# A change to a kernel

A Trainium2 kernel in raw Bass. Each change is traced through the code before it is run; then its result is given, and at the end why.

## The inputs

From the reference program:

~~~python
D_MODEL = 1024
BATCH = 1
SEQ = 1024
DEPTH = 1
CHUNK = 64
D_RNN = 1280
N_LRU_BLOCKS = 16
LRU_BLOCK = D_RNN // N_LRU_BLOCKS
CONV_WIDTH = 4
LRU_C = 8.0
N_HEADS = 16
N_KV_HEADS = 4
HEAD_DIM = 64
Q_GROUP = N_HEADS // N_KV_HEADS
WINDOW = 128
WINDOW_CHUNKS = WINDOW // CHUNK
D_ATTN = N_HEADS * HEAD_DIM
D_KV = N_KV_HEADS * HEAD_DIM
D_FF = ((-(-8 * D_MODEL // 3)) + 255) // 256 * 256
RMS_EPS = 1e-6
IN_SPLITS = [D_RNN, D_RNN, D_ATTN, D_KV, D_KV, D_MODEL, D_MODEL]
D_IN = sum(IN_SPLITS)
kernel_name = "hybrid_rglru_swa_sink_alibi_sandwich"
_drawn_inputs = setup_inputs
def setup_inputs(seed: int = 0) -> dict:
    key = jax.random.key(seed)
    ks = jax.random.split(key, 24)
    f32 = jnp.float32
    L = DEPTH
    def nrm(k, shape, fan_in):
        return jax.random.normal(k, shape, f32) * (fan_in ** -0.5)
    def gain(k, shape):
        return 1.0 + 0.05 * jax.random.normal(k, shape, f32)
    u = jax.random.uniform(ks[9], (L, D_RNN), f32, 0.9, 0.999)
    a0 = u ** (1.0 / LRU_C)
    lru_lambda = jnp.log(a0) - jnp.log1p(-a0)
    return {
        "x": jax.random.normal(ks[0], (BATCH, SEQ, D_MODEL), f32),
        "norm_pre_mix": gain(ks[1], (L, D_MODEL)),
        "w_in": nrm(ks[2], (L, D_MODEL, D_IN), D_MODEL),
        "conv_w": nrm(ks[3], (L, CONV_WIDTH, D_RNN), CONV_WIDTH),
        "conv_b": 0.02 * jax.random.normal(ks[4], (L, D_RNN), f32),
        "w_rg": nrm(ks[5], (L, N_LRU_BLOCKS, LRU_BLOCK, LRU_BLOCK), LRU_BLOCK),
        "b_rg": 0.02 * jax.random.normal(ks[6], (L, D_RNN), f32),
        "w_ig": nrm(ks[7], (L, N_LRU_BLOCKS, LRU_BLOCK, LRU_BLOCK), LRU_BLOCK),
        "b_ig": 0.02 * jax.random.normal(ks[8], (L, D_RNN), f32),
        "lru_lambda": lru_lambda,
        "attn_sinks": 0.5 * jax.random.normal(ks[10], (L, N_HEADS), f32),
        "w_lru_br": nrm(ks[11], (L, D_RNN, D_MODEL), D_RNN),
        "w_attn_br": nrm(ks[12], (L, D_ATTN, D_MODEL), D_ATTN),
        "b_gate": 0.02 * jax.random.normal(ks[13], (L, 2 * D_MODEL), f32),
        "w_out": nrm(ks[14], (L, D_MODEL, D_MODEL), D_MODEL),
        "norm_post_mix": gain(ks[15], (L, D_MODEL)),
        "norm_pre_ffn": gain(ks[16], (L, D_MODEL)),
        "w_ffn_gate": nrm(ks[17], (L, D_MODEL, D_FF), D_MODEL),
        "w_ffn_up": nrm(ks[18], (L, D_MODEL, D_FF), D_MODEL),
        "w_ffn_down": nrm(ks[19], (L, D_FF, D_MODEL), D_FF),
        "norm_post_ffn": gain(ks[20], (L, D_MODEL)),
    }
def setup_inputs(seed=0):
    import zlib
    import numpy as np
    out = dict(_drawn_inputs(seed))
    spreads = {}
    factors = {'b_rg': 8.0, 'b_ig': 8.0, 'b_gate': 8.0}
    for name, (base, spread) in spreads.items():
        noise = np.random.default_rng([zlib.crc32(name.encode()), seed]).standard_normal(out[name].shape)
        drawn = base * np.exp(spread * noise) if base else spread * noise
        out[name] = __import__('jax').numpy.asarray(drawn.astype(out[name].dtype))
    for name, factor in factors.items():
        out[name] = (out[name] * factor).astype(out[name].dtype)
    return out
~~~

## The kernel

This version passes the check below. Parts that the changes do not touch are left out, as marked.

~~~python
from contextlib import ExitStack
import numpy as np
import concourse.bass as bass
from concourse import mybir
F32 = mybir.dt.float32
F32R = mybir.dt.float32r
ACT = mybir.ActivationFunctionType
ALU = mybir.AluOpType
AX_X = mybir.AxisListType.X
P = 128
D = 1024
KD = D // P
SEQ = 1024
T = 512
HALVES = SEQ // T
D_RNN = 1280
KR = D_RNN // P
N_BLK = 16
BLK = D_RNN // N_BLK
TAPS = 4
# ... lines 21 to 28 left out
EPS = 1e-6
LRU_C = 8.0
MASKED = -1e30
RING = 4
CAP = 4 * P
# ... lines 34 to 41 stand in the diff
F_STEP = UNIT + UNIT
DOWN = [4, 4, 4, 4, 3, 3]
MIX_STAGES = [("head", L_HEAD, 2), ("step", L_STEP, 2), ("tail", L_TAIL, 1), ("v", V_BLOCKS, 1),
              ("q", UNIT, KD), ("a", A_STEP, KD), ("b", B_STEP, KD), ("o", UNIT, KD)]
FFN_STAGES = [("f", F_STEP, KF), ("d", DOWN, KD)]
def stage_bases(stages, base):
    out = {}
    for name, sizes, groups in stages:
        out[name] = base
        base += len(sizes) * groups
    return out, base
BASE = []
# ... lines 54 to 61 left out
PARAMS = {}
# ... lines 63 to 66 left out
    PARAMS[_name] = _at
    _at += _w
N_PARAMS = _at
WARM_UP = 24
PREP_STEPS = 17
DVE_LAST = 5
HALVED = PARAMS["b_rg"]
def build(nc, x_d, par_d, alibi_d, eye_d, w_d, x1_d, out_d):
    with ExitStack() as ctx:
        cursor = [0]
        def at(name, shape, dt, offset=None):
            size = 4 * int(np.prod(shape[1:]))
            size = (size + 31) // 32 * 32
            if offset is None:
                offset = cursor[0]
                cursor[0] += size
            return nc.alloc_sbuf_tensor_at(name, shape, dt, offset=offset + sbuf0)
        def sem(name):
            return ctx.enter_context(nc.semaphore(name))
        sbuf0 = (nc.sbuf_base + 31) // 32 * 32
        w_raw = at("w_raw", [P, RING, CAP], F32)
        w_hi = at("w_hi", [P, RING, CAP], F32R)
        w_lo = at("w_lo", [P, RING, CAP], F32R)
        par = at("par", [P, N_PARAMS], F32)
        half_b = at("half_b", [P, N_PARAMS - HALVED], F32)
        sp = at("sp", [P, 4, KR], F32)
        sp2 = at("sp2", [P, KR], F32)
        ones = at("ones", [P, P], F32)
        ones_r = at("ones_r", [P, P], F32R)
        eye = at("eye", [P, P], F32)
        alibi = at("alibi", [P, 8, 2 * CH], F32)
        u_carry = at("u_carry", [P, KR, TAPS - 1], F32)
        h_carry = at("h_carry", [P, KR], F32)
        dev = at("dev", [P, T // P], F32)
        stat = at("stat", [P, 6, 8], F32)
        acc = at("acc", [P, T], F32)
# ... lines 103 to 107 left out
        rstd_b = at("rstd_b", [P, T], F32)
# ... lines 109 to 114 left out
        reg_h = cursor[0]
        h_hi = at("h_hi", [P, KD, T], F32R)
        x1_all = at("x1_all", [P, KD, T], F32, reg_h)
        h_lo = at("h_lo", [P, KD, T], F32R)
        rows = at("rows", [P, KD, T], F32)
# ... lines 120 to 125 stand in the diff
        q_hi = at("q_hi", [P, KD // 2, 2 * T], F32R)
        q_lo = at("q_lo", [P, KD // 2, 2 * T], F32R)
        uc_hi = at("uc_hi", [P, 4, T], F32R, reg_c)
        uc_lo = at("uc_lo", [P, 4, T], F32R, reg_c + 16 * T)
        uc = at("uc", [P, 4, T], F32, reg_c + 32 * T)
        gy = at("gy", [P, 4, T], F32, reg_c + 48 * T)
# ... lines 132 to 139 left out
        u_raw = at("u_raw", [P, TAPS - 1 + T], F32, reg_p + 16 * T)
# ... lines 141 to 144 left out
        g_s = at("g_s", [P, T], F32)
        f_hi = at("f_hi", [P, KF, T], F32R, reg_b)
        f_lo = at("f_lo", [P, KF, T], F32R, reg_b + 4 * KF * T)
        assert reg_b + 8 * KF * T <= cursor[0]
        assert sbuf0 + cursor[0] <= nc.sbuf_usable_end, (sbuf0 + cursor[0], nc.sbuf_usable_end)
# ... lines 150 to 161 stand in the diff
        xs_loaded = [sem(f"xs_loaded{i}") for i in range(2)]
        x1_stored, out_stored = sem("x1_stored"), sem("out_stored")
        w_hi_made, w_lo_made = sem("w_hi_made"), sem("w_lo_made")
        blocks_done = sem("blocks_done")
        prep_act, prep_dve, zeroed = sem("prep_act"), sem("prep_dve"), sem("zeroed")
        squared, summed, stat_mm, dev_made, rstd_made = (
            sem("squared"), sem("summed"), sem("stat_mm"), sem("dev_made"), sem("rstd_made"))
        acc_hi_made, acc_lo_made = sem("acc_hi_made"), sem("acc_lo_made")
        table_in = sem("table_in")
        summed_0 = sem("summed_0")
        diag_made, spread, rstd_copied = sem("diag_made"), sem("spread"), sem("rstd_copied")
        normed, h_hi_made, h_lo_made = sem("normed"), sem("h_hi_made"), sem("h_lo_made")
        u_ctx, u_copied, tap0, taps, uc_hi_made, uc_lo_made = (
            sem("u_ctx"), sem("u_copied"), sem("tap0"), sem("taps"), sem("uc_hi_made"),
            sem("uc_lo_made"))
        r_made, i_made, th_made, exp_made, root_made, a_made, gelu_made, lru_hi_made = (
            sem("r_made"), sem("i_made"), sem("th_made"), sem("exp_made"), sem("root_made"),
            sem("a_made"), sem("gelu_made"), sem("lru_hi_made"))
        iu_made, loss_made, amp_made, b_made, scanned, h_kept, lru_made, lru_lo_made = (
            sem("iu_made"), sem("loss_made"), sem("amp_made"), sem("b_made"), sem("scanned"),
# ... lines 182 to 195 left out
        row_out = sem("row_out")
# ... lines 197 to 201 left out
        def wait_pos(eng, s, value):
            if not isinstance(value, int) or value > 0:
                eng.wait_ge(s, value)
        def own_wait(eng):
            eng.sem_inc(waits_closed, 1)
        def col(name, t, n=1):
            return par[:, bass.ds(t + PARAMS[name], n)]
# ... lines 209 to 216 left out
        def rd(ap):
            return ap.bitcast(F32)
        def sum_base(n):
            return (KD + 1) * (n - 1)
        def acc_hi_of(n):
            return acc_hi_b if n in (1, 3, 5) else acc_hi_a
        def rstd_of(n):
            return rstd_b if n in (1, 3, 5) else rstd_a
# ... lines 225 to 254 stand in the diff
                stream(FFN_STAGES, BASE[h])
        @block.gpsimd
        def _(pool):
            nc.gpsimd.memset(ones[:], 1.0).then_inc(zeroed, 1)
            nc.gpsimd.memset(u_carry[:], 0.0).then_inc(zeroed, 1)
            nc.gpsimd.memset(h_carry[:], 0.0).then_inc(zeroed, 1)
            nc.gpsimd.memset(rd(k_hi[:, :, 0:CH]), 0.0).then_inc(zeroed, 1)
            nc.gpsimd.memset(rd(k_lo[:, :, 0:CH]), 0.0).then_inc(zeroed, 1)
            nc.gpsimd.memset(rd(v_hl[0:CH, 0, :, :]), 0.0).then_inc(zeroed, 1)
            def split(sizes, n, turn):
                for b, size in enumerate(sizes):
                    s, w = b % RING, slice(0, size * P)
                    pool.wait_ge(w_loaded[s], (turn + b // RING + 1) * 16)
                    wait_pos(pool, blocks_done, n + b - RING + 1)
                    own_wait(pool)
                    nc.gpsimd.tensor_scalar(w_hi[:, s, w], w_raw[:, s, w], 1.0, 0.0,
                                            ALU.mult, ALU.add).then_inc(w_hi_made, 1)
                    pool.wait_ge(w_hi_made, n + b + 1)
                    nc.gpsimd.tensor_tensor(w_lo[:, s, w], w_raw[:, s, w], rd(w_hi[:, s, w]),
                                            ALU.subtract).then_inc(w_lo_made, 1)
            def stream(stages, bases):
                for name, sizes, groups in stages:
                    per = 1 if len(sizes) % RING == 0 else 2
                    sizes2, base = sizes * per, bases[name]
                    n_it = groups // per
                    first = 1 if base == 0 else 0
# ... lines 281 to 303 left out
        def _(pe):
            mm = nc.tensor.matmul
            def project(bank, n, slot, sizes, hi, lo, ready=None, tiles=None, inner=None,
                        inner_at=0):
                total, k = sum(sizes), 0
                out = ps[:, bank, :] if isinstance(bank, int) else ps[:, bass.ds(bank, 1), :]
                for b, size in enumerate(sizes):
                    pe.wait_ge(w_lo_made, n + b + 1)
                    s = (slot + b) % RING
                    for q in range(size):
                        if ready:
                            pe.wait_ge(ready[0], ready[1] + k + 1)
                        w = slice(q * P, (q + 1) * P)
                        kk = tiles[k] if tiles else k
                        if hi is q_hi:
                            x_hi, x_lo = q_tile(hi, kk // 2, kk % 2), q_tile(lo, kk // 2, kk % 2)
                        elif isinstance(kk, int):
                            x_hi, x_lo = hi[:, kk, :], lo[:, kk, :]
                        else:
                            x_hi, x_lo = hi[:, bass.ds(kk, 1), :], lo[:, bass.ds(kk, 1), :]
                        mm(out, w_hi[:, s, w], x_hi, start=(k == 0), stop=False)
                        mm(out, w_hi[:, s, w], x_lo, start=False, stop=False)
                        last = mm(out, w_lo[:, s, w], x_hi, start=False,
                                  stop=(k == total - 1))
                        k += 1
# ... lines 329 to 337 stand in the diff
            def spread_rstd(done):
                pe.wait_ge(diag_made, done)
                mm(ps[:, BK_RSTD, :], ones[:], rstd_a[:], start=True, stop=True).then_inc(spread, 1)
            def stat_sum(n):
# ... lines 342 to 344 left out
                wait_pos(pe, biased, NCH * min((n + 1) // 2, HALVES))
                mm(ps[:, BK_STAT, :], ones_r[:], acc_hi_of(n)[:], start=True, stop=False)
                mm(ps[:, BK_STAT, :], ones_r[:], acc_lo[:], start=False, stop=True).then_inc(stat_mm, 1)
            def gates(h, j, n, size, slot, q, first=None):
# ... lines 349 to 392 stand in the diff
                project(BK_K[0], n, 0, UNIT, h_hi, h_lo)
                gates(h, 8, n + 2, 3, 2, 0)
                pe.wait_ge(u_copied, 2 * KR * (h + 1))
                project(BK_K[1], n + 4, 0, UNIT, h_hi, h_lo)
                gates(h, 9, n + 6, 2, 2, 1)
                pe.wait_ge(gelu_made, KR * (h + 1))
                pe.wait_ge(dev_made, 3 if h else 1)
                for b in range(4):
                    pe.wait_ge(w_lo_made, n_v + b + 1)
                    for m in range(4):
                        out = ps[:, BK_V[m], 0:D_KV]
                        for q in range(2):
# ... lines 405 to 409 left out
                            last = mm(out, h_hi[:, k, t], w_lo[:, b, w], start=False, stop=(k == KD - 1))
                    last.then_inc(blocks_done, 1)
# ... lines 412 to 420 left out
            def scores(h, c):
# ... lines 422 to 426 left out
                for p in range(PAIRS):
                    for b in range(2):
# ... lines 429 to 432 left out
                        last = mm(out, q_lo[:, t, cq], kd_hi[:, p, :, :], start=False, stop=True)
                last.then_inc(qk_done, 1)
            def turn_probs(h, c):
# ... lines 436 to 438 left out
                for i in range(8):
                    last = nc.tensor.transpose(ps[:, BK_PT + i // 4, (i % 4) * P:(i % 4 + 1) * P],
                                               prob[:, i, :], eye[:])
                last.then_inc(pt_done, 1)
            def weigh_values(h, c):
# ... lines 444 to 446 left out
                for half in range(2):
                    for p in range(PAIRS):
# ... lines 449 to 452 left out
                        last = mm(out, v, pt_lo[:, t, :], start=False, stop=True)
# ... lines 454 to 483 left out
            def attn_branch(h):
                base = BASE[h]["b"]
# ... lines 486 to 507 left out
            def ffn_up(h):
                base = BASE[h]["f"]
                for t in range(2):
                    if t == 0:
                        pe.wait_ge(row_out, 2 * (KD * (1 + h) + 1))
                    else:
                        pe.wait_ge(silu_made, KF * h + t)
                    project(0, base + 4 * t, 0, UNIT, h_hi, h_lo,
                            (h_lo_made, KD * (2 + h)) if t == 0 else None)
                    if t == 0:
                        pe.wait_ge(row_out, 2 * (KD * (1 + h) + 2))
                    else:
                        pe.wait_ge(f_made, KF * h + t)
                    project(1, base + 4 * t + 2, 2, UNIT, h_hi, h_lo)
                stat_sum(6 if h else 4)
                with pe.Fori(2, KF) as t:
                    pe.wait_ge(silu_made, t + KF * h)
                    project(0, t * 4 + base, 0, UNIT, h_hi, h_lo)
                    pe.wait_ge(f_made, t + KF * h)
                    project(1, t * 4 + (base + 2), 2, UNIT, h_hi, h_lo)
# ... lines 528 to 540 stand in the diff
                          (attn_part, KD * (h + 1)), (mg_lo_made, KD * h, 2 + 2 * h))
            for h in range(HALVES):
                ffn_up(h)
                if h == 0:
                    stat_sum(5)
# ... lines 546 to 548 left out
            pe.wait_ge(row_out, 2 * KD * 4 - 2)
            narrow_sum(acc, True, False)
            pe.wait_ge(row_out, 2 * KD * 4 - 1)
            narrow_sum(sq, False, True)
            spread_rstd(2)
        @block.scalar
        def _(act):
            fn = nc.scalar.activation
            def load_xs(s, t, src):
                act.dma_start(xs[:, t % 2, :], src[t]).then_inc(xs_loaded[t % 2], 16)
            def deviation(n):
                act.wait_ge(stat_mm, n + 1)
                fn(rstd_of(n)[:], ps[:, BK_STAT, :], ACT.Sqrt, bias=eps_ap, scale=1.0 / D)\
                    .then_inc(dev_made, 1)
# ... lines 563 to 571 stand in the diff
                fn(sq[:], src, ACT.Square).then_inc(squared, 1)
# ... lines 573 to 578 stand in the diff
                wait_pos(act, taps, J * 3)
                own_wait(act)
                fn(u_raw[:, 0:TAPS - 1], u_carry[:, bass.ds(j, 1), :], ACT.Copy).then_inc(u_ctx, 1)
                fn(u_raw[:, TAPS - 1:], ps[:, bank, :], ACT.Copy).then_inc(u_copied, 1)
                act.wait_ge(u_ctx, J + 1)
                own_wait(act)
                fn(u_carry[:, bass.ds(j, 1), :], ps[:, bank, T - TAPS + 1:T], ACT.Copy)\
                    .then_inc(u_copied, 1)
                act.wait_ge(u_copied, J * 2 + 1)
                own_wait(act)
                fn(uc[:, q, :], u_raw[:, 0:T], ACT.Identity, bias=col("conv_b", j),
                   scale=col("conv_w", j)).then_inc(tap0, 1)
            def conv_hi(h, j, q):
                act.wait_ge(taps, (j + KR * h) * 3 + 3)
                fn(uc_hi[:, q, :], uc[:, q, :], ACT.Copy).then_inc(uc_hi_made, 1)
            def gate_fns(h, j, n):
                J = j + KR * h
                act.wait_ge(blocks_done, n + 2)
                own_wait(act)
                fn(g_r[:], ps[:, 4, :], ACT.Tanh, bias=half_col("b_rg", j), scale=0.5)\
                    .then_inc(r_made, 1)
                fn(g_i[:], ps[:, 5, :], ACT.Tanh, bias=half_col("b_ig", j), scale=0.5)\
                    .then_inc(i_made, 1)
                act.wait_ge(r_made, J + 1)
                own_wait(act)
                fn(g_a[:], g_r[:], ACT.Exp, bias=sp[:, 0, bass.ds(j, 1)],
                   scale=sp[:, 0, bass.ds(j, 1)]).then_inc(exp_made, 1)
                fn(g_r[:], g_r[:], ACT.Tanh, bias=sp2[:, bass.ds(j, 1)],
                   scale=sp2[:, bass.ds(j, 1)]).then_inc(th_made, 1)
            def gate_root(h, j):
                J = j + KR * h
                act.wait_ge(th_made, J + 1)
                fn(g_s[:], g_r[:], ACT.Sqrt).then_inc(root_made, 1)
            def gelu(h, j, done, q, bank=2):
                J = j + KR * h
                act.wait_ge(blocks_done, done)
                fn(gy[:, q, :], ps[:, bank, :], ACT.Gelu_apprx_tanh).then_inc(gelu_made, 1)
            def decay(h, j):
                act.wait_ge(amp_made, j + KR * h + 1)
                act.wait_ge(loss_made, j + KR * h + 1)
                fn(g_a[:], g_r[:], ACT.Identity, bias=one_ap, scale=-1.0).then_inc(a_made, 1)
            def lru_out_hi(h, j):
                act.wait_ge(lru_made, j + KR * h + 1)
                own_wait(act)
                fn(lru_hi[:, bass.ds(j, 1), :], g_h[:], ACT.Copy).then_inc(lru_hi_made, 1)
# ... lines 624 to 639 stand in the diff
                for j in range(2, KR):
                    n = 6 * (j - 2) + BASE[h]["step"]
# ... lines 642 to 652 stand in the diff
                for half in range(2):
                    r = slice(64 * half, 64 * half + 64)
                    fn(kd_hi[r, :, half, :], rd(k_hi[r, :, bass.ds(c * CH, 2 * CH)]), ACT.Copy)\
                        .then_inc(kd_hi_made, 1)
            def shift_v(h):
                act.wait_ge(v_hi_made, 4 * h + 2)
                fn(v_hi[CH:P, 0:NCH:2], rd(v_hi[0:CH, 1:NCH + 1:2]), ACT.Copy)\
                    .then_inc(v_hi_made, 1)
                fn(v_hi[0:CH, 2:NCH + 1:2], rd(v_hi[CH:P, 1:NCH + 1:2]), ACT.Copy)\
                    .then_inc(v_hi_made, 1)
            def kvq(h):
                n, n_q = BASE[h]["tail"], BASE[h]["q"]
                if h:
                    act.wait_ge(pv_done, NCH)
                    fn(k_hi[:, :, 0:CH], rd(k_hi[:, :, T:T + CH]), ACT.Copy).then_inc(kept_hi, 1)
                    fn(v_hi[0:CH, 0], rd(v_hi[0:CH, NCH]), ACT.Copy).then_inc(kept_hi, 1)
# ... lines 669 to 708 left out
            def attention(h):
# ... lines 710 to 715 left out
                def gate(c, C):
# ... lines 717 to 719 left out
                    fn(xs[:, 0, :], ps[:, 0, :], ACT.Tanh, bias=half_col("b_gate_lru", c),
                       scale=0.5).then_inc(ga_made, 1)
# ... lines 722 to 753 left out
            def attn_branch(h):
                def tile(c, C):
# ... lines 756 to 759 left out
                    fn(tmp[:, 0, :], ps[:, 0, :], ACT.Tanh, bias=half_col("b_gate_attn", c),
                       scale=0.5).then_inc(gb_made, 1)
# ... lines 762 to 769 left out
            def row_tile(n, t, done):
                act.wait_ge(blocks_done, done)
                bank = ps[:, bass.ds(t, 1), :]
# ... lines 773 to 795 left out
            def load_one(src, t, q):
                own_wait(act)
                act.dma_start(xs[:, q, :], src[bass.ds(t, 1), :, :]
                              .rearrange("o p t -> (o p) t")).then_inc(xs_loaded[q], 16)
            def x1_out(h, t):
                act.wait_ge(added, t + (KD * h + 1))
                own_wait(act)
                act.dma_start(x1_d[h][bass.ds(t, 1), :, :].rearrange("o p t -> (o p) t"),
                              rows[:, bass.ds(t, 1), :].rearrange("p o t -> p (o t)"))\
                    .then_inc(x1_stored, 16)
                act.wait_ge(summed, t + (sum_base(3 + 2 * h) + 1))
# ... lines 807 to 819 stand in the diff
                recurrent(h)
                kvq(h)
                attention(h)
                attn_branch(h)
# ... lines 824 to 829 left out
            for h in range(HALVES):
                def tile(t, F):
                    act.wait_ge(blocks_done, t * 4 + (BASE[h]["f"] + 2))
                    if isinstance(t, int) and t == 0:
                        act.wait_ge(h_lo_made, KD * (3 + h))
# ... lines 835 to 888 left out
        def _(dve):
            tt, ts, stt = nc.vector.tensor_tensor, nc.vector.tensor_scalar, nc.vector.scalar_tensor_tensor
# ... lines 891 to 905 left out
            def normalise(k, gain, rstd, src, loaded):
                for t in range(KD):
                    dve.wait_ge(*loaded(t))
                    if t >= 2:
                        dve.wait_ge(h_lo_made, KD * k + t - 1)
# ... lines 911 to 915 left out
            def norm_lo(k, t):
                dve.wait_ge(normed, KD * k + t + 1)
                dve.wait_ge(h_hi_made, KD * k + t + 1)
                tt(h_lo[:, t, :], tmp[:, t % 2, :], rd(h_hi[:, t, :]), ALU.subtract)\
                    .then_inc(h_lo_made, 1)
            def xs_at(s):
                return lambda t: (xs_loaded[t % 2], 16 * (4 * s + t // 2 + 1))
            def conv(h, j, q):
                J = j + KR * h
                dve.wait_ge(tap0, J + 1)
                for k in range(1, TAPS):
                    if k > 1:
# ... lines 928 to 933 stand in the diff
                tt(uc_lo[:, q, :], uc[:, q, :], rd(uc_hi[:, q, :]), ALU.subtract)\
                    .then_inc(uc_lo_made, 1)
            def recurrence(h, j, q):
                J = j + KR * h
                dve.wait_ge(i_made, J + 1)
                stt(g_i[:], g_i[:], 1.0, uc[:, q, :], ALU.add, ALU.mult).then_inc(iu_made, 1)
                dve.wait_ge(exp_made, J + 1)
                dve.wait_ge(root_made, J + 1)
                stt(g_r[:], g_a[:], 1.0, g_r[:], ALU.add, ALU.mult).then_inc(loss_made, 1)
                stt(g_s[:], g_a[:], 1.0, g_s[:], ALU.add, ALU.mult).then_inc(amp_made, 1)
                dve.wait_ge(amp_made, J + 1)
                dve.wait_ge(iu_made, J + 1)
                stt(g_i[:], g_s[:], 0.5, g_i[:], ALU.mult, ALU.mult).then_inc(b_made, 1)
                dve.wait_ge(b_made, J + 1)
                dve.wait_ge(a_made, J + 1)
                nc.vector.tensor_tensor_scan(g_h[:], g_a[:], g_i[:], h_carry[:, bass.ds(j, 1)],
                                             ALU.mult, ALU.add).then_inc(scanned, 1)
                dve.wait_ge(scanned, J + 1)
                own_wait(dve)
                nc.vector.tensor_copy(h_carry[:, bass.ds(j, 1)], g_h[:, T - 1:T]).then_inc(h_kept, 1)
                dve.wait_ge(gelu_made, J + 1)
                dve.wait_ge(h_kept, J + 1)
                tt(g_h[:], g_h[:], gy[:, q, :], ALU.mult).then_inc(lru_made, 1)
            def lru_out_lo(h, j):
                J = j + KR * h
                dve.wait_ge(lru_hi_made, J + 1)
                dve.wait_ge(lru_made, J + 1)
                tt(lru_lo[:, bass.ds(j, 1), :], g_h[:], rd(lru_hi[:, bass.ds(j, 1), :]), ALU.subtract)\
# ... lines 962 to 974 stand in the diff
                        r = slice(64 * half, 64 * half + 64)
                        nc.vector.memset(rd(kd[r, :, 1 - half, :]), 0.0).then_inc(kd_zeroed, 1)
                for j in range(2, KR):
                    conv(h, j, j % 4)
# ... lines 979 to 989 left out
            def kvq(h):
                if h:
                    dve.wait_ge(pv_done, NCH)
                    nc.vector.tensor_copy(k_lo[:, :, 0:CH], rd(k_lo[:, :, T:T + CH])).then_inc(kept_lo, 1)
                    nc.vector.tensor_copy(v_lo[0:CH, 0], rd(v_lo[0:CH, NCH])).then_inc(kept_lo, 1)
# ... lines 995 to 1105 left out
            def rows_in(n, r0, between):
# ... lines 1107 to 1110 left out
                with dve.Fori(2, KD - (n == 7)) as t:
                    add_square(n, t, (row_out, t * 2 + (2 * r0 + 1)))
                if n != 7:
                    split_acc(n)
            def add_norm(n, gain, a0, s, it, q):
                c = it * 2 + q
                stt(rows[:, bass.ds(c, 1), :], rows[:, bass.ds(c, 1), :], col(gain, c), rstd_of(n)[:],
                    ALU.mult, ALU.mult).then_inc(scaled, 1)
                dve.wait_ge(scaled, c + (a0 + 1))
                dve.wait_ge(xs_loaded[q], it * 16 + (64 * s + 16))
                tt(rows[:, bass.ds(c, 1), :], rows[:, bass.ds(c, 1), :], xs[:, q, :], ALU.add)\
# ... lines 1122 to 1149 stand in the diff
                dve.wait_ge(rstd_made, n + 1)
                tt(rstd_a.rearrange("p (m t) -> p m t", t=P),
# ... lines 1152 to 1166 stand in the diff
                kvq(h)
                attention(h)
                attn_branch(h)
                dve.wait_ge(mg_lo_made, KD * (h + 1))
                if h == 0:
                    rows_in(2, 0, lambda: normalise(1, "g_pre_mix", rstd_b[:],
                                                    lambda t: xs[:, t % 2, :], xs_at(1)))
                else:
                    rows_in(4, KD, lambda: normalise(2, "g_pre_ffn", rstd_b[:],
                                                     lambda t: xs[:, t % 2, :], xs_at(3)))
            for h in range(HALVES):
                def tile(t, F):
                    dve.wait_ge(silu_made, F + 1)
                    dve.wait_ge(blocks_done, t * 4 + (BASE[h]["f"] + 4))
                    if not isinstance(F, int) or F:
                        dve.wait_ge(f_lo_made, F)
                    tt(tmp[:, 1, :], ps[:, 1, :], tmp[:, 0, :], ALU.mult).then_inc(f_made, 1)
# ... lines 1184 to 1223 left out
def weight_streams(w_in, w_rg, w_ig, w_lru_br, w_attn_br, w_out, w_gate, w_up, w_down):
# ... lines 1225 to 1229 left out
    def gate(w, j):
# ... lines 1231 to 1233 left out
        first, last = (1, 3) if j == 0 else (0, 2) if j in (4, 9) else (0, 3)
        part = full[(j + first) * P:(j + last) * P, j * P:(j + 1) * P]
# ... lines 1236 to 1269 left out
def kernel(**inputs):
# ... lines 1271 to 1276 left out
             np.concatenate([by_tile(one["conv_w"][k]) for k in range(TAPS)], axis=1),
             by_tile(one["conv_b"]), by_tile(one["lru_lambda"]), one["attn_sinks"][score_heads()],
# ... lines 1279 to 1292 left out
    dram = {k: nc.dram_tensor(k, v.shape, F32, kind="ExternalInput").ap() for k, v in arrays.items()}
# ... lines 1294 to 1300 left out
~~~

## The check

Each version is built for the chip and then run in the instruction-level simulator with its race detector on. The run must end, and the outputs must be finite and agree with the reference within bounds. A version can fail by a data race, a semaphore race, a deadlock, NaN or inf, wrong values, a read of memory that it has not written, or a refusal by the build. The simulator fills memory that was never written with NaN and refuses most reads of bytes that still belong to an earlier tile.

## Change 1, to the kernel above

~~~diff
--- before.py
+++ after.py
@@ -34,8 +34,16 @@
 UNIT = [4, 4]
 GATE = [3, 3]
 L_HEAD = UNIT + UNIT
-L_STEP = UNIT + [2, 2] + UNIT + (UNIT + GATE + UNIT) * 3
+L_STEP = UNIT + UNIT + [2, 2] + (UNIT + UNIT + GATE) * 3
 L_TAIL = UNIT + [3, 3] + UNIT + [2, 2]
+def step_offsets():
+    out, at = [], 0
+    for g in (2, 3, 3, 3):
+        y = at + (8 + 2 * g) * P
+        out += [at, at + CAP, y, y + CAP, at + 8 * P, at + (8 + g) * P]
+        at = y + 8 * P
+    return out
+OFFSETS = {"step": step_offsets()}
 V_BLOCKS = [4, 4, 4, 4]
 A_STEP = [2, 2, 2, 2] + [3, 3, 2, 2]
 B_STEP = UNIT + UNIT
@@ -120,6 +128,8 @@
         reg_b = cursor[0]
         lru_hi = at("lru_hi", [P, KR, T], F32R)
         lru_lo = at("lru_lo", [P, KR, T], F32R)
+        xg_hi = at("xg_hi", [P, KD, T], F32R, reg_b)
+        xg_lo = at("xg_lo", [P, KD, T], F32R, reg_b + 4 * KD * T)
         mg_hi = at("mg_hi", [P, KD, T], F32R, reg_b)
         mg_lo = at("mg_lo", [P, KD, T], F32R, reg_b + 4 * KD * T)
         reg_c = cursor[0]
@@ -150,12 +160,14 @@
         ps = ctx.enter_context(nc.psum_tensor("ps", [P, 8, 512], F32))
         BK_STAT = 3
         BK_RSTD = 4
-        BK_U, BK_Y = (0, 1), (2, 6)
+        BK_U, BK_Y = (0, 1), ((2, 3), (2, 6))
         BK_K = (1, 0)
         BK_V = (2, 3, 6, 7)
         BK_S, BK_PT, BK_PV = 2, 4, 6
         w_loaded = [sem(f"w_loaded{i}") for i in range(RING)]
-        par_loaded = sem("par_loaded")
+        par_loaded, eye_loaded = sem("par_loaded"), sem("eye_loaded")
+        xg_hi_made, xg_lo_made, y_scaled = sem("xg_hi_made"), sem("xg_lo_made"), sem("y_scaled")
+        rstd_kept = sem("rstd_kept")
         x0_loaded = [sem(f"x0_loaded{t}") for t in range(KD)]
         x1_all_loaded = sem("x1_all_loaded")
         alibi_loaded = sem("alibi_loaded")
@@ -225,30 +237,34 @@
         block = ctx.enter_context(nc.Block())
         @block.sync
         def _(sp_eng):
-            def load(dram, g, sizes, n):
-                off = 0
+            def load(dram, g, sizes, n, offsets=None):
+                end = 0
                 for b, size in enumerate(sizes):
+                    off = offsets[b] if offsets else end
                     wait_pos(sp_eng, w_lo_made, n + b - RING + 1)
                     sp_eng.dma_start(w_raw[:, b % RING, 0:size * P],
                                      dram[g, :, off:off + size * P]).then_inc(w_loaded[b % RING], 16)
-                    off += size * P
+                    end = off + size * P
             def stream(stages, bases):
                 for name, sizes, groups in stages:
                     per = 1 if len(sizes) % RING == 0 else 2
+                    offsets = OFFSETS[name] if name in OFFSETS else None
                     sizes2, dram, base = sizes * per, w_d[name], bases[name]
                     n_it = groups // per
                     first = 1 if base == 0 else 0
-                    if first:
-                        load(dram, 0, sizes2, 0)
                     if n_it - first == 1:
-                        load(dram, first, sizes2, base + first * len(sizes2))
+                        load(dram, first, sizes2, base + first * len(sizes2), offsets)
                     elif n_it > first:
                         with sp_eng.Fori(first, n_it) as g:
-                            load(dram, g, sizes2, g * len(sizes2) + base)
+                            load(dram, g, sizes2, g * len(sizes2) + base, offsets)
+            sp_eng.dma_start(par[:], par_d).then_inc(par_loaded, 16)
             for t in range(KD):
                 sp_eng.dma_start(rows[:, t, :], x_d[0][t]).then_inc(x0_loaded[t], 16)
-            sp_eng.dma_start(par[:], par_d).then_inc(par_loaded, 16)
-            sp_eng.dma_start(eye[:], eye_d).then_inc(par_loaded, 16)
+                if t in (0, 1, 3, 4):
+                    b = (0, 1, 3, 4).index(t)
+                    sp_eng.dma_start(w_raw[:, b, :], w_d["head"][0, :, b * CAP:(b + 1) * CAP])\
+                        .then_inc(w_loaded[b], 16)
+            sp_eng.dma_start(eye[:], eye_d).then_inc(eye_loaded, 16)
             for h in range(HALVES):
                 stream(MIX_STAGES, BASE[h])
             for h in range(HALVES):
@@ -329,9 +345,9 @@
                     last.then_inc(blocks_done, 1)
                     if inner and b == inner_at:
                         inner()
-            def narrow_sum(part, start, stop):
+            def narrow_sum(part, start, stop, bank=0):
                 for m in range(T // P):
-                    last = mm(ps[:, m, 0:2], part[:, m * P:(m + 1) * P], ones[:, 0:2],
+                    last = mm(ps[:, bank + m, 0:2], part[:, m * P:(m + 1) * P], ones[:, 0:2],
                               start=start, stop=stop)
                 if stop:
                     last.then_inc(stat_mm, 1)
@@ -349,44 +365,53 @@
                 J = j + KR * h
                 last_tile = size == 2 and first is None
                 pe.wait_ge(uc_lo_made, J + (1 if last_tile else 2))
-                if last_tile:
-                    pe.wait_ge(r_made, J)
-                    pe.wait_ge(i_made, J)
+                wait_pos(pe, r_made, J)
+                wait_pos(pe, i_made, J)
                 tiles = first or [(q + d) % 4 for d in (-1, 0, 1)][:size]
                 for g in range(2):
                     project(4 + g, n + g, slot + g, [size], uc_hi, uc_lo, tiles=tiles)
-            def head(h, j, ready):
+            def head(h, j):
                 n = BASE[h]["head"] + 4 * j
-                wait_pos(pe, row_out, 2 * (BK_Y[j] + 1) * h)
+                hi, lo = (h_hi, h_lo) if h else (xg_hi, xg_lo)
+                wait_pos(pe, row_out, 2 * (BK_Y[h][j] + 1) * h)
                 for b in range(2):
-                    for u, bank in enumerate((BK_U[j], BK_Y[j])):
+                    for u, bank in enumerate((BK_U[j], BK_Y[h][j])):
                         pe.wait_ge(w_lo_made, n + 2 * b + u + 1)
                         for q in range(4):
                             k, w = 4 * b + q, slice(q * P, (q + 1) * P)
-                            if ready:
-                                pe.wait_ge(h_lo_made, KD * h + k + 1)
+                            if j == 0 and u == 0:
+                                pe.wait_ge(*((h_lo_made, KD + k + 1) if h else (xg_lo_made, k + 1)))
                             s = 2 * b + u
-                            mm(ps[:, bank, :], w_hi[:, s, w], h_hi[:, k, :], start=(k == 0), stop=False)
-                            mm(ps[:, bank, :], w_hi[:, s, w], h_lo[:, k, :], start=False, stop=False)
-                            last = mm(ps[:, bank, :], w_lo[:, s, w], h_hi[:, k, :], start=False,
+                            mm(ps[:, bank, :], w_hi[:, s, w], hi[:, k, :], start=(k == 0), stop=False)
+                            mm(ps[:, bank, :], w_hi[:, s, w], lo[:, k, :], start=False, stop=False)
+                            last = mm(ps[:, bank, :], w_lo[:, s, w], hi[:, k, :], start=False,
                                       stop=(k == KD - 1))
                         last.then_inc(blocks_done, 1)
+                        if h == 0 and u == 0 and (j, b) == (0, 1):
+                            pe.wait_ge(summed_0, KD - 1)
+                            narrow_sum(acc, True, True, 4)
+                        if h == 0 and u == 0 and (j, b) == (1, 0):
+                            spread_rstd(1)
             def recurrent(h):
                 for j in range(2):
-                    head(h, j, j == 0)
+                    head(h, j)
                 if h:
                     stat_sum(2)
                 for j in range(2, KR):
                     n, slot = 6 * (j - 2) + BASE[h]["step"], 6 * (j - 2)
-                    wait_pos(pe, u_copied, (j + KR * h) * 2)
-                    project(0, n, slot, UNIT, h_hi, h_lo)
+                    first = j == 2
+                    pe.wait_ge(u_copied, (j - first + KR * h) * 2)
+                    project(0, n, slot, UNIT, h_hi, h_lo, (h_lo_made, 0) if first and h == 0 else None)
+                    if first and h == 0:
+                        pe.wait_ge(y_scaled, 1)
+                    else:
+                        pe.wait_ge(gelu_made, j - first + KR * h)
+                    project(2, n + 2, slot + 2, UNIT, h_hi, h_lo)
                     i = j - 2
                     if i in (0, 4):
-                        gates(h, i, n + 2, 2, slot + 2, 0, [(i - (i > 0)) % 4, (i + (i == 0)) % 4])
+                        gates(h, i, n + 4, 2, slot + 4, 0, [(i - (i > 0)) % 4, (i + (i == 0)) % 4])
                     else:
-                        gates(h, i, n + 2, 3, slot + 2, i)
-                    wait_pos(pe, gelu_made, j + KR * h)
-                    project(2, n + 4, slot + 4, UNIT, h_hi, h_lo)
+                        gates(h, i, n + 4, 3, slot + 4, i)
             def kvq(h):
                 n, n_v, n_q = BASE[h]["tail"], BASE[h]["v"], BASE[h]["q"]
                 wait_pos(pe, row_out, 2 * KD * h)
@@ -528,13 +553,10 @@
             pe.wait_ge(zeroed, 6)
             with pe.Fori(0, WARM_UP) as _:
                 mm(ps[:, 7, 0:P], ones[:], ones[:], start=True, stop=True)
-            pe.wait_ge(summed_0, KD - 1)
-            narrow_sum(acc, True, True)
-            spread_rstd(1)
             for h in range(HALVES):
                 recurrent(h)
                 kvq(h)
-                pe.wait_ge(par_loaded, 32)
+                pe.wait_ge(eye_loaded, 16)
                 attention(h)
                 attn_branch(h)
                 out_tiles(BASE[h]["o"], UNIT, mg_hi, mg_lo, (gb_made, KD * (h + 1)),
@@ -563,9 +585,9 @@
             def acc_hi(n):
                 act.wait_ge(summed, sum_base(n + 1))
                 fn(acc_hi_of(n)[:], acc[:], ACT.Copy).then_inc(acc_hi_made, 1)
-            def narrow_deviation(n):
+            def narrow_deviation(n, bank=0):
                 act.wait_ge(stat_mm, n + 1)
-                fn(dev.rearrange("p (m o) -> p m o", o=1), ps[:, 0:4, 0:1], ACT.Sqrt, bias=eps_ap,
+                fn(dev.rearrange("p (m o) -> p m o", o=1), ps[:, bank:bank + 4, 0:1], ACT.Sqrt, bias=eps_ap,
                    scale=1.0 / D).then_inc(dev_made, 1)
             def square(n, t, src):
                 wait_pos(act, summed, t + (sum_base(n) + 1))
@@ -573,6 +595,15 @@
             def norm_hi(k, t):
                 act.wait_ge(normed, KD * k + t + 1)
                 fn(h_hi[:, t, :], tmp[:, t % 2, :], ACT.Copy).then_inc(h_hi_made, 1)
+            def conv_scaled(j):
+                wait_pos(act, taps, j * 3)
+                fn(u_raw[:, 0:TAPS - 1], u_carry[:, bass.ds(j, 1), :], ACT.Copy).then_inc(u_ctx, 1)
+                act.wait_ge(u_copied, j * 2 + 1)
+                act.wait_ge(u_ctx, j + 1)
+                fn(u_carry[:, bass.ds(j, 1), :], u_raw[:, T:T + TAPS - 1], ACT.Copy)\
+                    .then_inc(u_copied, 1)
+                fn(uc[:, j, :], u_raw[:, 0:T], ACT.Identity, bias=col("conv_b", j),
+                   scale=col("conv_w", j)).then_inc(tap0, 1)
             def conv_in(h, j, done, q, bank=0):
                 J = j + KR * h
                 act.wait_ge(blocks_done, done)
@@ -624,16 +655,18 @@
             def recurrent(h):
                 for j in range(2):
                     done = BASE[h]["head"] + 4 * j
-                    conv_in(h, j, done + 3, j, BK_U[j])
-                    conv_hi(h, j, j)
-                    gelu(h, j, done + 4, j, BK_Y[j])
+                    if h:
+                        conv_in(h, j, done + 3, j, BK_U[j])
+                        conv_hi(h, j, j)
+                        gelu(h, j, done + 4, j, BK_Y[h][j])
+                    else:
+                        conv_scaled(j)
+                        conv_hi(h, j, j)
+                        act.wait_ge(y_scaled, j + 1)
+                        fn(gy[:, j, :], gy[:, j, :], ACT.Gelu_apprx_tanh).then_inc(gelu_made, 1)
                 if h:
                     deviation(2)
                 else:
-                    lam = par[:, PARAMS["lam"]:PARAMS["lam"] + KR]
-                    fn(sp[:, 0, :], lam, ACT.Abs).then_inc(prep_act, 1)
-                    act.wait_ge(prep_act, 1)
-                    fn(sp[:, 1, :], sp[:, 0, :], ACT.Exp, scale=-1.0).then_inc(prep_act, 1)
                     act.wait_ge(prep_dve, PREP_STEPS)
                 for q in range(2):
                     load_xs(2 * h, q, x_d[1 - h])
@@ -642,11 +675,11 @@
                     conv_in(h, j, n + 2, j % 4)
                     if j > 2:
                         lru_out_hi(h, j - 3)
-                    gate_fns(h, j - 2, n + 2)
                     conv_hi(h, j, j % 4)
+                    gelu(h, j, n + 4, j % 4)
+                    gate_fns(h, j - 2, n + 4)
                     gate_root(h, j - 2)
                     decay(h, j - 2)
-                    gelu(h, j, n + 6, j % 4)
             def keys(c, C):
                 wait_pos(act, qk_done, C)
                 own_wait(act)
@@ -807,13 +840,21 @@
                 own_wait(act)
                 fn(sq[:], rows[:, bass.ds(t, 1), :], ACT.Square).then_inc(squared, 1)
             one_ap, eps_ap = 1.0, EPS
+            act.wait_ge(par_loaded, 16)
+            fn(sp[:, 0, :], par[:, PARAMS["lam"]:PARAMS["lam"] + KR], ACT.Abs).then_inc(prep_act, 1)
+            act.wait_ge(prep_act, 1)
+            fn(sp[:, 1, :], sp[:, 0, :], ACT.Exp, scale=-1.0).then_inc(prep_act, 1)
+            for t in range(KD):
+                act.wait_ge(x0_loaded[t], 16)
+                fn(xg_hi[:, t, :], rows[:, t, :], ACT.Copy, scale=col("g_pre_mix", t))\
+                    .then_inc(xg_hi_made, 1)
+                fn(x1_all[:, t, :], rows[:, t, :], ACT.Square).then_inc(squared, 1)
             act.wait_ge(zeroed, 6)
             fn(ones_r[:], ones[:], ACT.Copy).then_inc(acc_hi_made, 1)
-            for t in range(KD):
-                act.wait_ge(x0_loaded[t], 16)
-                fn(x1_all[:, t, :], rows[:, t, :], ACT.Square).then_inc(squared, 1)
-            narrow_deviation(0)
+            narrow_deviation(0, 4)
             act.dma_start(alibi[:], alibi_d[0]).then_inc(alibi_loaded, 16)
+            act.wait_ge(spread, 1)
+            fn(rstd_b[:], ps[:, BK_RSTD, :], ACT.Copy).then_inc(rstd_kept, 1)
             for t in range(KD):
                 norm_hi(0, t)
             for h in range(HALVES):
@@ -928,6 +969,14 @@
                         dve.wait_ge(taps, J * 3 + (k - 1))
                     stt(uc[:, q, :], u_raw[:, k:k + T], col("conv_w", j + KR * k), uc[:, q, :],
                         ALU.mult, ALU.add).then_inc(taps, 1)
+            def scale_u(j):
+                dve.wait_ge(blocks_done, 4 * j + 3)
+                wait_pos(dve, taps, j * 3)
+                wait_pos(dve, u_copied, j * 2)
+                tt(u_raw[:, TAPS - 1:], ps[:, BK_U[j], :], rstd_b[:], ALU.mult).then_inc(u_copied, 1)
+            def scale_y(j):
+                dve.wait_ge(blocks_done, 4 * j + 4)
+                tt(gy[:, j, :], ps[:, BK_Y[0][j], :], rstd_b[:], ALU.mult).then_inc(y_scaled, 1)
             def conv_lo(h, j, q):
                 J = j + KR * h
                 dve.wait_ge(uc_hi_made, J + 1)
@@ -962,13 +1011,15 @@
                     .then_inc(lru_lo_made, 1)
             def recurrent(h):
                 for j in range(2):
+                    if h == 0 and j:
+                        scale_u(j)
                     conv(h, j, j)
                     conv_lo(h, j, j)
                 if h:
                     invert(2)
                     dve.wait_ge(rstd_made, 3)
                 else:
-                    prepare()
+                    scale_y(1)
                 open_sum(1 + 2 * h)
                 for kd in (kd_hi, kd_lo):
                     for half in range(2):
@@ -1122,28 +1173,26 @@
                     .then_inc(added, 1)
             def sq_base(n):
                 return KD * {0: 0, 1: 1, 3: 2, 5: 3}[n]
-            def prepare():
-                dve.wait_ge(par_loaded, 32)
-                done = [0]
-                def step(ins):
-                    done[0] += 1
+            def prepare(part):
+                def step(n, ins):
                     ins.then_inc(prep_dve, 1)
-                    dve.wait_ge(prep_dve, done[0])
-                step(ts(half_b[:], par[:, HALVED:N_PARAMS], 0.5, None, ALU.mult))
-                dve.wait_ge(prep_act, 2)
+                    dve.wait_ge(prep_dve, n)
                 e, s, s2, poly = sp[:, 1, :], sp[:, 0, :], sp[:, 2, :], sp[:, 3, :]
-                step(ts(s, e, 2.0, None, ALU.add))
-                step(nc.vector.reciprocal(s2, s))
-                step(tt(s, e, s2, ALU.mult))
-                step(tt(s2, s, s, ALU.mult))
-                step(ts(poly, s2, 1.0 / 17, None, ALU.mult))
-                for m in (15, 13, 11, 9, 7, 5, 3):
-                    step(stt(poly, poly, 1.0 / m, s2, ALU.add, ALU.mult))
-                step(stt(poly, poly, 1.0, s, ALU.add, ALU.mult))
-                step(ts(s2, par[:, PARAMS["lam"]:PARAMS["lam"] + KR], -2.0, 0.0, ALU.mult, ALU.max))
-                step(stt(sp2[:], poly, 4.0, s2, ALU.mult, ALU.add))
-                step(ts(s, sp2[:], -2.0, None, ALU.mult))
-                assert done[0] == PREP_STEPS
+                if part == 0:
+                    step(1, ts(half_b[:], par[:, HALVED:N_PARAMS], 0.5, None, ALU.mult))
+                    dve.wait_ge(prep_act, 2)
+                    step(2, ts(s, e, 2.0, None, ALU.add))
+                    step(3, nc.vector.reciprocal(s2, s))
+                    step(4, tt(s, e, s2, ALU.mult))
+                    step(5, tt(s2, s, s, ALU.mult))
+                    step(6, ts(poly, s2, 1.0 / 17, None, ALU.mult))
+                else:
+                    for i, m in enumerate((15, 13, 11, 9, 7, 5, 3)):
+                        step(7 + i, stt(poly, poly, 1.0 / m, s2, ALU.add, ALU.mult))
+                    step(14, stt(poly, poly, 1.0, s, ALU.add, ALU.mult))
+                    step(15, ts(s2, par[:, PARAMS["lam"]:PARAMS["lam"] + KR], -2.0, 0.0, ALU.mult, ALU.max))
+                    step(16, stt(sp2[:], poly, 4.0, s2, ALU.mult, ALU.add))
+                    step(17, ts(s, sp2[:], -2.0, None, ALU.mult))
             def narrow_invert(n):
                 dve.wait_ge(dev_made, n + 1)
                 nc.vector.reciprocal(dev[:], dev[:]).then_inc(rstd_made, 1)
@@ -1152,15 +1201,25 @@
                    dev.rearrange("p (m o) -> p m o", o=1).broadcast_to([P, T // P, P]),
                    eye.rearrange("p (o t) -> p o t", o=1).broadcast_to([P, T // P, P]), ALU.mult)\
                     .then_inc(diag_made, 1)
-            for t in range(1, KD):
-                dve.wait_ge(squared, t + 1)
-                if t > 1:
-                    dve.wait_ge(summed_0, t - 1)
-                tt(acc[:], acc[:] if t > 1 else x1_all[:, 0, :], x1_all[:, t, :], ALU.add)\
-                    .then_inc(summed_0, 1)
-            dve.wait_ge(par_loaded, 32)
+            dve.wait_ge(par_loaded, 16)
+            for t in range(KD):
+                dve.wait_ge(xg_hi_made, t + 1)
+                dve.wait_ge(x0_loaded[t], 16)
+                stt(xg_lo[:, t, :], rows[:, t, :], col("g_pre_mix", t), rd(xg_hi[:, t, :]),
+                    ALU.mult, ALU.subtract).then_inc(xg_lo_made, 1)
+                if t:
+                    dve.wait_ge(squared, t + 1)
+                    if t > 1:
+                        dve.wait_ge(summed_0, t - 1)
+                    tt(acc[:], acc[:] if t > 1 else x1_all[:, 0, :], x1_all[:, t, :], ALU.add)\
+                        .then_inc(summed_0, 1)
+            prepare(0)
+            dve.wait_ge(eye_loaded, 16)
             narrow_invert(0)
-            dve.wait_ge(spread, 1)
+            prepare(1)
+            dve.wait_ge(rstd_kept, 1)
+            scale_u(0)
+            scale_y(0)
             normalise(0, "g_pre_mix", ps[:, BK_RSTD, :], lambda t: rows[:, t, :], lambda t: (x0_loaded[t], 16))
             for h in range(HALVES):
                 recurrent(h)
~~~

### Trace

1. Hunks in order.
 - `L_STEP`: sizes reordered to u, y, gates. `step_offsets` and `OFFSETS["step"]` are new.
 - `xg_hi`/`xg_lo` overlay `lru_hi`/`lru_lo` at `reg_b`.
 - `BK_Y` becomes per half: (2, 3), then (2, 6). New semaphores are `eye_loaded`, `xg_hi_made`, `xg_lo_made`, `y_scaled`, `rstd_kept`.
 - Sync: `par` first, head group 0 loads placed among the x tiles, `eye` last.
 - PE: `narrow_sum` takes a bank, `gates` always waits `r_made`/`i_made`, `head` reads `xg` in half 0 and hosts the statistics, and the step order is u, y, gates.
 - ACT: `conv_scaled`, gelu in place on `gy`, `rstd_b` copied from bank 4, step order changed.
 - DVE: `scale_u`, `scale_y`, `prepare` in two parts, `xg_lo` in the opening loop.

2. Weight offsets. For g=2, at=0: u at 0 and 4P, y=12P and 16P, gates at 8P and 10P, next at=20P. For g=3: u at 20P and 24P, gates at 28P and 31P, y at 34P and 38P, next 42P. These are the positions that the old order UNIT, gates, UNIT gave. There are 24 offsets for 24 sizes, and 24 % 4 == 0 gives `per` = 1. Host packing is partly left out, but no printed line of it changes.

3. Head group 0. Slots 0..3 receive CAP columns each and one increment of 16. `first` is 1 only for base 0, and then `n_it - first == 1` loads group 1 with n=4, waiting `w_lo_made` 1 and up. Does any other stage lose group 0? Only base 0 has `first` = 1, which is the head of half 0.

4. Block numbering in a step. PE issues u at n, n+1, y at n+2, n+3, gates at n+4, n+5, with slots slot, slot+2, slot+4. ACT waits n+2 for `conv_in`, n+4 for gelu, and (n+4)+2 for `gate_fns`. All match.

5. `xg`. ACT waits `par_loaded` 16 and `x0_loaded[t]`, writes `xg_hi`; DVE waits `xg_hi_made` t+1 and writes `xg_lo`; PE waits `xg_lo_made` k+1 for k=0..7 in j=0, u=0, before u=1 uses the same k. Size: 16 tiles inside the 20 of `lru_hi`/`lru_lo`. Can `lru_out_hi(h, 0)` overwrite it early? It follows `lru_made`, which needs `gate_fns(0)` at `blocks_done` n+6, after both heads on PE. The copy uses a per-partition scale, which an ACTIVATE takes.

6. Squares use `x1_all`, the bytes of `h_hi`. `norm_hi(0, t)` waits `normed`, issued after DVE consumed all squares; PE's `summed_0` 7 leads to `stat_mm`, `dev_made` and `diag_made`, so the order is carried.

7. PSUM at the start. Head j=0 writes banks 0 and 2. After block 3, `narrow_sum(acc, True, True, 4)` writes banks 4..7; the warm-up in bank 7 is an earlier PE write. ACT reads banks 4..7 after `stat_mm` 1. `spread_rstd(1)` rewrites bank 4 after `diag_made` 1, which follows `dev_made`. ACT copies bank 4 after `spread`; DVE reads it in `normalise` after `rstd_kept`, so the two readers do not collide. Gates of i=0 write bank 4: PE has passed `h_lo_made` 8 in `project(0, ...)` of j=2, after every `normalise` read.

8. Does the opening deadlock? PE needs `summed_0` 7, which DVE gives without PE. Then PE issues block 4, runs j=1 block 0, and waits `diag_made`; DVE gives it after `prepare(0)`, which needs only `prep_act` 2, `eye_loaded` and `dev_made`. ACT passes `spread` and gives `rstd_kept`; DVE then finds `blocks_done` 3 and 4 and goes on to `normalise`, with ACT in `norm_hi`. No cycle.

9. `u_copied` has two writers. `scale_u(0)` gives 1; ACT waits 1 and gives 2 with the carry; `scale_u(1)` waits 2 and gives 3; ACT waits 3 and gives 4. `conv_in` for J=2 gives 5 and 6 and waits 5. Each increment is ordered behind the one before. PE for j=2 waits 2 (bank 0 read), for j=3 waits 6, and for j=2 of half 1 waits 22.

10. `u_raw`. `scale_u(1)` overwrites columns 3 on: the tap0 read ended because DVE waited `tap0` 1, the carry read ended with `u_copied` 2, and taps of J=0 ended with `taps` 3. ACT rewrites columns 0..2 after `taps` 3. Carry from `u_raw[:, T:T+3]` is the last three tokens, already scaled. At J=2 `conv_in` overwrites `u_raw` after `taps` 6, whose `tap0` 2 came from an ACT instruction behind the last carry read; ScalarE's queue is strict FIFO by the Trainium skill's PSUM page.

11. Banks 2 and 3. j=2 of half 0 waits `y_scaled` 1, so bank 2 has been read. j=3 waits `gelu_made` 3, whose third is the read for J=2. Half 1, j=2 waits 11, the gelu of J=10 from bank 2. Bank 3, read by `scale_y(1)`, is next used for V in `kvq`, after `gelu_made` 10, which follows `y_scaled` 2. Bank 1 follows `u_copied` 3 likewise.

12. Gates banks 4 and 5. With gelu now ahead of `gate_fns`, `gelu_made` no longer covers them; `wait_pos(pe, r_made, J)` and the `i_made` wait do. Middle trip i=3: `r_made` 3 and `i_made` 3 mean that gates 0..2 were read. In half 1, i=0 waits 10 on each.

13. Slots in the ring of four. `conv_hi` at j=4 writes slot 0; gates(1) read slots 0, 1, 2 in step j=3, and `conv_in` at j=4 waited for a later block, which closes it. gelu at j=4 rewrites `gy[:, 0, :]`; `lru_out_hi(1)` just before it waited `lru_made` 2, so tile 0 was multiplied.

14. Step deadlock. ACT at j=3: `conv_in`, `lru_out_hi(0)`, `conv_hi`, gelu, then `gate_fns(1)`. PE's y needs `gelu_made` 3 from step 2; gates(1) need `uc_lo_made` 3 and `r_made` 1. All come from earlier steps. The DVE loop body at 979-989 is left out, but none of these moves adds a need on a later DVE item.

15. `prepare`. Steps number 1..6, 7..13, 14..17, total 17 = `PREP_STEPS`, each waited before the next. `sp[:, 0, :]` is overwritten at step 2 after `prep_act` 2, when Exp has read it. ACT waits `prep_dve` 17 before any gate.

16. Values. The gain is folded into x per partition and rstd varies along the free dimension, so scaling the product by `rstd_b` equals projecting normalised x. `rstd_b` is rewritten by the deviation of sum 1, after `open_sum(1)`, which DVE issues behind `scale_y(1)`. `scale_u` and `scale_y` take one PSUM and one SBUF input, legal on VectorE.

17. `own_wait` is absent from `conv_scaled`. All indices there are Python integers and each data hazard has its own wait, so no printed fault follows.

18. Weighing. No fault is established. The riskiest access is bank 4, passed from narrow sum to spread rstd, to the ACT copy, to `normalise`, to gates; `rstd_kept` and the `(h_lo_made, 0)` wait close it. The gate banks rest on the `r_made`/`i_made` waits. Remaining risk lies in the unseen placement of buffers near `reg_p` and in the scaled Copy. The forecast is a pass.

Verdict before the run: it passes the check (chance of passing: 83 in 100).

### Result

The version passed the check. It also gave the right result on a Trainium2 chip.

## Why change 1 passed

A near version failed with a data race:

~~~text
PsumBankConflict: PSUM bank conflict (core 0): PE WRITE(ps) and the earlier Activation READ(ps) both use PSUM bank 4, partitions 0-31, and nothing orders them: the earlier instruction is Activation instruction #49 and engine PE is only synchronized with Activation instructions through #48.
Prior Instruction I-8377 : ACT Activation out=[dt.float32@g_r_94_set:[[512, 128], [1, 512]]] in=[dt.float32@ps_set+2048:[[4096, 128], [1, 512]], dt.float32@half_b_53_set:[[36, 128], [1, 1]], 0.5, 0] func=ActivationFunctionType.Tanh  update:S[r_made]++1
[cut]
~~~

From that version to this one:

~~~diff
--- before.py
+++ after.py
@@ -366,7 +366,6 @@
                 last_tile = size == 2 and first is None
                 pe.wait_ge(uc_lo_made, J + (1 if last_tile else 2))
-                if last_tile:
-                    pe.wait_ge(r_made, J)
-                    pe.wait_ge(i_made, J)
+                wait_pos(pe, r_made, J)
+                wait_pos(pe, i_made, J)
                 tiles = first or [(q + d) % 4 for d in (-1, 0, 1)][:size]
                 for g in range(2):
~~~

The weak place is banks 4 and 5, which each step's `gates` rewrite after `gate_fns` of the tile before. Formerly scalar ran `gate_fns` before `conv_hi`. For full gates PE waited `uc_lo_made` at J + 2, which needed the `conv_hi` queued behind the previous `gate_fns`, so the read of bank 4 was covered; only the last tile, waiting J + 1, needed `r_made` and `i_made`. The change puts `conv_hi` and `gelu` ahead of `gate_fns`, so neither `uc_lo_made` nor `gelu_made` implies that the Tanh reads ended.

`wait_pos(pe, r_made, J)` and `wait_pos(pe, i_made, J)` restore the order for every tile. The near version kept them under `if last_tile:`. Its message names a Tanh that updates `r_made` and reads bank 4, with PE synchronized only through #48. Counting scalar instructions, DMAs included, #48 is likely the `gelu` of j = 2 and #49 the first `gate_fns` Tanh, so the unprinted PE write is likely `gates` of tile 1.

The deciding rule is from the message: two engines on one PSUM bank and quadrant need an order. The Trainium skill's PSUM page says the same of the chip, as a collision. The near version on a chip: not run.

The trace in hindsight. The forecast was right. Step 12 decided it, naming the `r_made` and `i_made` waits. One phrase there is false: "`gelu_made` no longer covers them". It did not cover them before: the old gates at step j came ahead of that step's `gelu_made` wait, and the earlier wait, j - 1, reached only the `gelu` of j - 2, queued before the `gate_fns` in question. The cover was `uc_lo_made` J + 2, through `conv_hi`. The counts 3 and 10 in step 12 are right. Step 14 rested partly on left-out lines, the DVE step body; step 16 on an unseen call for sum 1. The pass settles these and the `reg_p` placement doubt for this run.

To carry over. When instructions on one engine are reordered, list each cross-engine wait that covered a PSUM read only because its increment was queued behind that read, and check that something, such as a wait on the read itself, now orders that read before the next matmul into the bank.
